# A change to a kernel

A Trainium2 kernel in raw Bass. Each change is traced through the code before it is run; then its result is given, and at the end why.

## The inputs

From the reference program:

~~~python
D_MODEL = 2048
BATCH = 1
SEQ = 256
DEPTH = 1
DEC_BATCH = 8
DEC_SEQ = 8
PAST_LEN = 2048
PAGE_SIZE = 128
ATT_HEADS = 8
HEAD_DIM = 128
D_ATT = ATT_HEADS * HEAD_DIM
D_CONV = D_MODEL - D_ATT
CONV_WIDTH = 3
DIL_PAIRS = ((128, 1), (512, 4), (2048, 16))
ATT_WINDOW = max(w for w, _ in DIL_PAIRS)
BAND_BLOCK = 128
ROPE_THETA = 10000.0
PEER_HEADS = 8
N_SUBKEYS = 128
N_EXPERTS = N_SUBKEYS * N_SUBKEYS
PEER_KEY_DIM = 256
PEER_TOPK = 16
PEER_TOKEN_BLOCK = 128
PLE_DIM = 256
DEEPNORM_ALPHA = (2.0 * DEPTH) ** 0.25
DEEPNORM_BETA = (8.0 * DEPTH) ** -0.25
LN_EPS = 1e-5
kernel_name = "hymba_dilated_conv_peer_decoder_step"
_drawn_inputs = setup_inputs
def setup_inputs(seed: int = 0) -> dict:
    key = jax.random.key(seed)
    ks = jax.random.split(key, 24)
    nrm = lambda k, shape, s: jax.random.normal(k, shape, jnp.float32) * s
    n_buf = min(ATT_WINDOW, PAST_LEN)
    d_in = 3 * D_ATT + 3 * D_CONV
    return {
        "x_prompt": nrm(ks[0], (BATCH, SEQ, D_MODEL), 1.0),
        "x_sample": nrm(ks[1], (DEC_BATCH, DEC_SEQ, D_MODEL), 1.0),
        "state_attn_k": nrm(ks[2], (DEPTH, DEC_BATCH, n_buf, ATT_HEADS, HEAD_DIM), 1.0),
        "state_attn_v": nrm(ks[3], (DEPTH, DEC_BATCH, n_buf, ATT_HEADS, HEAD_DIM), 1.0),
        "state_conv": nrm(ks[4], (DEPTH, DEC_BATCH, CONV_WIDTH - 1, D_CONV), 1.0),
        "p_prompt": nrm(ks[5], (DEPTH, BATCH, SEQ, PLE_DIM), 1.0),
        "p_sample": nrm(ks[6], (DEPTH, DEC_BATCH, DEC_SEQ, PLE_DIM), 1.0),
        "w_in": nrm(ks[7], (DEPTH, D_MODEL, d_in), D_MODEL ** -0.5),
        "w_conv": nrm(ks[8], (DEPTH, CONV_WIDTH, D_CONV), CONV_WIDTH ** -0.5),
        "w_out": nrm(ks[9], (DEPTH, D_MODEL, D_MODEL), D_MODEL ** -0.5 * DEEPNORM_BETA),
        "ln1_g": 1.0 + nrm(ks[10], (DEPTH, D_MODEL), 0.01),
        "ln1_b": nrm(ks[11], (DEPTH, D_MODEL), 0.01),
        "peer_wq": nrm(ks[12], (DEPTH, D_MODEL, PEER_HEADS * PEER_KEY_DIM), D_MODEL ** -0.5),
        "peer_subkeys": nrm(ks[13], (DEPTH, 2, N_SUBKEYS, PEER_KEY_DIM // 2), (PEER_KEY_DIM // 2) ** -0.5),
        "peer_u": nrm(ks[14], (DEPTH, N_EXPERTS, D_MODEL), D_MODEL ** -0.5),
        "peer_v": nrm(ks[15], (DEPTH, N_EXPERTS, D_MODEL), DEEPNORM_BETA),
        "ln2_g": 1.0 + nrm(ks[16], (DEPTH, D_MODEL), 0.01),
        "ln2_b": nrm(ks[17], (DEPTH, D_MODEL), 0.01),
        "ple_gate": nrm(ks[18], (DEPTH, D_MODEL, D_MODEL), D_MODEL ** -0.5),
        "ple_proj": nrm(ks[19], (DEPTH, PLE_DIM, D_MODEL), PLE_DIM ** -0.5),
    }
def setup_inputs(seed=0):
    import zlib
    import numpy as np
    out = dict(_drawn_inputs(seed))
    spreads = {}
    factors = {}
    for name, (base, spread) in spreads.items():
        noise = np.random.default_rng([zlib.crc32(name.encode()), seed]).standard_normal(out[name].shape)
        drawn = base * np.exp(spread * noise) if base else spread * noise
        out[name] = __import__('jax').numpy.asarray(drawn.astype(out[name].dtype))
    for name, factor in factors.items():
        out[name] = (out[name] * factor).astype(out[name].dtype)
    return out
~~~

## The kernel

This version passes the check below. Parts that the changes do not touch are left out, as marked.

~~~python
import concourse.bass as bass
from concourse import mybir
from contextlib import ExitStack
D = 2048
HEADS, DH = 8, 128
DA = HEADS * DH
DC = D - DA
TP, NB, NS = 256, 8, 8
TS = NB * NS
N = TS + TP
PAST = 2048
KT = D // 128
SCALE = float(DH) ** -0.5
ALPHA = 2.0 ** 0.25
EPS = 1e-5
TILES = [(0, TS), (TS, 128), (TS + 128, 128)]
PH, NK, TOPK = 8, 128, 16
NF = 2 * PH
PLE = 256
CW = 512
KP = 4
PPC = KT // KP
GA, RA = 96, 8
OLD = 16 * GA
GB, RB = 128, 4
SCOLS = GA * RA + TS + GB * RB
ZW = 2 + TP + NB * (2 + NS)
Z0 = 2 + TP
NSLOT = 8
PHASES = [("u", 1, 8), ("u", 2, 8), ("v", 1, 8), ("u", 0, 4), ("v", 2, 8), ("v", 0, 4)]
STARTS = [sum(p[2] for p in PHASES[:n]) for n in range(len(PHASES))]
BLOCKS = sum(p[2] for p in PHASES)
def decoder_step(nc, x_p, x_s, st_k, st_v, st_c, p_p, p_s, w_in, w_conv, w_out, ln1_g, ln1_b,
# ... lines 34 to 39 left out
    ALU = mybir.AluOpType
    ACT = mybir.ActivationFunctionType
    AX = mybir.AxisListType.X
    ds = bass.ds
    KB = 1024
# ... lines 45 to 49 left out
    vst = st_v.rearrange("a b n h d -> (a b) n (h d)")
    oks = o_ks.rearrange("a b n h d -> (a b) n (h d)")
    ovs = o_vs.rearrange("a b n h d -> (a b) n (h d)")
# ... lines 53 to 60 left out
    BASE = 16512
    used = []
    def at(name, shape, dt, off):
        used.append(name)
        return nc.alloc_sbuf_tensor_at(name, shape, dt, offset=BASE + off)
# ... lines 66 to 68 left out
    ka = at("keys_old", [GA, RA, DA], f32, 0)
    kb = at("keys_last", [GB, RB, DA], f32, 32 * KB)
# ... lines 71 to 78 left out
    va = at("values_old", [GA, RA, DA], f32, 48 * KB)
    vb = at("values_last", [GB, RB, DA], f32, 80 * KB)
# ... lines 81 to 86 left out
    qkv_s = at("qkv_decode", [TS, 3 * DA], f32, 96 * KB)
    qt = at("q_T", [128, HEADS, N], f32, 108 * KB)
# ... lines 89 to 93 left out
    ppt = at("prompt_probs_T", [128, 2, 3, 128], f32, 147 * KB)
    ktb = at("old_k_T", [128, 2, 512], f32, 128 * KB)
    ssm = at("decode_scores", [64, SCOLS], f32, 132 * KB)
    pta = at("probs_T_old", [GA, RA, 64], f32, 138 * KB)
    ptb = at("probs_T_last", [GB, RB, 64], f32, 140 * KB)
    ptc = at("probs_T_new", [TS, 64], f32, 141 * KB)
    qpad = at("q_padded", [128, HEADS, 64], f32, 142 * KB)
    thi = at("act_T_hi", [128, KT, N], f32r, 152 * KB)
    tlo = at("act_T_lo", [128, KT, N], f32r, 172 * KB)
    yacc = at("expert_sums", [128, 3, D], f32, 152 * KB)
    yhalf = at("expert_sums_half", [TS, D], f32, 176 * KB)
    S0 = 184 * KB
    top = at("top_values", [128, NF, TOPK], f32, S0)
    topi = at("top_keys", [128, NF, TOPK], u32, S0 + 1 * KB)
# ... lines 108 to 115 left out
    def small(name, shape, dt, size):
        n = size
        for s in shape[1:]:
            n *= s
        t = at(name, shape, dt, off[0])
        off[0] += (n + 31) // 32 * 32
        return t
    ident = small("identity", [128, 128], f32, 4)
# ... lines 124 to 127 left out
    mx = small("row_max", [128, 4], f32, 4)
# ... lines 129 to 143 left out
    ms_add = small("decode_mask_add", [64, SCOLS], bf16, 2)
    ms_mul = small("decode_mask_mul", [64, SCOLS], bf16, 2)
    mc_add = small("new_mask_add", [64, NB, TS], bf16, 2)
    mc_mul = small("new_mask_mul", [64, NB, TS], bf16, 2)
# ... lines 148 to 159 left out
    with ctx:
        PS = ctx.enter_context(nc.psum_tensor("psum", [128, 8, 512], f32))
        sem = lambda name: ctx.enter_context(nc.semaphore(name))
# ... lines 163 to 168 left out
        dstep = sem("dve_step")
# ... lines 170 to 174 left out
        s_score, s_neg, s_exp, s_prob = sem("p_scores"), sem("p_negmax"), sem("p_exp"), sem("p_probs")
        s_pT, s_pok, s_pv, s_po = sem("p_probs_T"), sem("p_probs_T_ok"), sem("p_out"), sem("p_out_copied")
        k_in, v_in, v_used = sem("keys_in"), sem("values_in"), sem("values_used")
        q_pad, kT_raw, kT_ok = sem("q_pad_ready"), sem("old_kT_psum"), sem("old_kT_copied")
        d_score, d_neg, d_exp, d_prob = sem("d_scores"), sem("d_negmax"), sem("d_exp"), sem("d_probs")
        d_pT, d_pok = sem("d_probs_T"), sem("d_probs_T_ok")
        att_ok = sem("decode_att_done")
        var_ok, std_ok = sem("ln_var_ready"), sem("ln_std_ready")
        ln_ok = sem("ln_done")
        ln1_in, ln2_in = sem("ln1_in"), sem("ln2_in")
        sc_psum, sc_ok = sem("scores_psum"), sem("scores_copied")
        g_sub, g_exp = sem("gate_logits"), sem("gate_exp")
        g_free, g_token = sem("ring_free"), sem("pool_token_done")
# ... lines 188 to 198 left out
        def rows_of(buf, t):
            return buf[0:TILES[t][1], t, :]
        block = ctx.enter_context(nc.Block())
        @block.sync
        def _(sp):
            copies = [0]
            def copy_part(src, dst, b, j):
                n = (PAST - NS) * DA // 128
                s = src[b, NS:PAST, :] if isinstance(b, int) else src[ds(b, 1), NS:PAST, :].rearrange("a n d -> (a n) d")
                o = dst[b, 0:PAST - NS, :] if isinstance(b, int) else dst[ds(b, 1), 0:PAST - NS, :].rearrange("a n d -> (a n) d")
                s = s.rearrange("n d -> (n d)").rearrange("(p m) -> p m", m=n)
                o = o.rearrange("n d -> (n d)").rearrange("(p m) -> p m", m=n)
                sp.dma_start(o[16 * j:16 * j + 16, :], s[16 * j:16 * j + 16, :]).then_inc(kvcopy, 16)
            def load_piece(view, cols, pc, k):
                slot = k % 2
                if not (isinstance(pc, int) and pc < 2):
                    sp.wait_ge(w_lo_ready, pc - 1)
                sp.dma_start(raw[:, slot, :, :], view[:, k * KP:(k + 1) * KP, cols]).then_inc(w_in_s[slot], 16)
            def load_chunks(view, col0, pc0, pairs, src=None, dst=None, b0=0, peel=False):
                if peel:
                    for h in range(2):
                        for k in range(PPC):
                            load_piece(view, slice(col0 + h * CW, col0 + (h + 1) * CW), pc0 + h * PPC + k, k)
                            copy_part(src, dst, b0, PPC * h + k)
                    col0, pc0, b0, pairs = col0 + 2 * CW, pc0 + 2 * PPC, b0 + 1, pairs - 1
                if pairs == 1:
                    for h in range(2):
                        for k in range(PPC):
                            load_piece(view, slice(col0 + h * CW, col0 + (h + 1) * CW), pc0 + h * PPC + k, k)
                            if src is not None:
                                copy_part(src, dst, b0, PPC * h + k)
                    return
                with sp.Fori(0, pairs) as i:
                    for h in range(2):
                        for k in range(PPC):
                            load_piece(view, ds(i * (2 * CW) + (col0 + h * CW), CW),
                                       i * (2 * PPC) + (pc0 + h * PPC + k), k)
                            if src is not None:
                                copy_part(src, dst, i + b0, PPC * h + k)
            sp.dma_start(ident[:, :], c_ident).then_inc(x_in, 16)
            sp.dma_start(xt[:, 1:3, :], xp_v).then_inc(x_in, 16)
            sp.dma_start(xt[0:TS, 0, :], xs_v).then_inc(x_in, 16)
            sp.dma_start(crow[:, :], st_c.rearrange("a b j d -> (a b j) d")).then_inc(c_in, 16)
            sp.dma_start(subn[:, :, :], subkeys.rearrange("a q k c -> k (a q) c")).then_inc(c_in, 16)
            for dst, src in ((cosb, c_cos), (sinb, c_sin), (mp_add, c_mp_add), (mp_mul, c_mp_mul),
                             (ms_add, c_ms_add), (ms_mul, c_ms_mul), (mc_add, c_mc_add),
                             (mc_mul, c_mc_mul), (iota, c_iota)):
                sp.dma_start(dst[...], src).then_inc(c2_in, 16)
            with nc.allow_non_contiguous_dma(reason="3072 weights, once"):
                sp.dma_start(cw[:, :, :], w_conv.rearrange("a j (f p) -> p (a j) f", p=128)).then_inc(c2_in, 16)
# ... lines 249 to 252 left out
            sp.wait_ge(rope_ok, 1)
            sp.dma_start(okp, qkv_p[:, :, DA:2 * DA]).then_inc(out_s, 16)
            sp.dma_start(ovp, qkv_p[:, :, 2 * DA:3 * DA]).then_inc(out_s, 16)
            for b in range(NB):
                sp.dma_start(oks[b, PAST - NS:PAST, :], qkv_s[b * NS:(b + 1) * NS, DA:2 * DA]).then_inc(out_s, 16)
                sp.dma_start(ovs[b, PAST - NS:PAST, :], qkv_s[b * NS:(b + 1) * NS, 2 * DA:3 * DA]).then_inc(out_s, 16)
            sp.wait_ge(zl_out, 1)
            sp.dma_start(o_cp.rearrange("a b j d -> (a b j) d"), zrows[0:2, :]).then_inc(zrow_s, 16)
            sp.dma_start(o_cs.rearrange("a b j d -> (a b j) d"), zrows[2:2 + 2 * NB, :]).then_inc(zrow_s, 16)
            sp.wait_ge(zrow_s, 32)
            def load_k(b):
                bb = ds(b, 1)
                sp.dma_start(ka[:, :, :], kst[bb, 0:OLD, :].rearrange("a (g r) d -> (a g) r d", r=16)[:, 0:RA, :]).then_inc(k_in, 16)
                sp.dma_start(kb[:, :, :], kst[bb, OLD:PAST, :].rearrange("a (g r) d -> (a g) r d", r=RB)).then_inc(k_in, 16)
            def load_v(b):
                bb = ds(b, 1)
                sp.dma_start(va[:, :, :], vst[bb, 0:OLD, :].rearrange("a (g r) d -> (a g) r d", r=16)[:, 0:RA, :]).then_inc(v_in, 16)
                sp.dma_start(vb[:, :, :], vst[bb, OLD:PAST, :].rearrange("a (g r) d -> (a g) r d", r=RB)).then_inc(v_in, 16)
            load_k(0)
            sp.wait_ge(out_s, 16 * (2 + 2 * NB))
            for j in range(8):
                copy_part(vst, ovs, 2, j)
            sp.wait_ge(s_po, HEADS)
            load_v(0)
            with sp.Fori(1, NB) as b:
                sp.wait_ge(kT_raw, b * 24)
                load_k(b)
                sp.wait_ge(v_used, b)
                load_v(b)
            sp.wait_ge(att_ok, 1)
            sp.dma_start(xt[:, 1:3, :], xp_v).then_inc(x_in, 16)
            sp.dma_start(xt[0:TS, 0, :], xs_v).then_inc(x_in, 16)
            sp.dma_start(ln1[:, 0, :], ln1_g.rearrange("a d -> (a d)").partition_broadcast(128)).then_inc(ln1_in, 16)
            sp.dma_start(ln1[:, 1, :], ln1_b.rearrange("a d -> (a d)").partition_broadcast(128)).then_inc(ln1_in, 16)
            load_chunks(wout_v, 0, 48, 2, kst, oks, 6)
            load_chunks(wq_v, 0, 64, 2, vst, ovs, 0)
            for b in range(3, 8):
                for j in range(8):
                    copy_part(vst, ovs, b, j)
            sp.dma_start(xt[TS:128, 0, :], xt[0:TS, 0, :]).then_inc(pack_in, 16)
            sp.wait_ge(sc_ok, 12)
            sp.dma_start(ln2[:, 0, :], ln2_g.rearrange("a d -> (a d)").partition_broadcast(128)).then_inc(ln2_in, 16)
            sp.dma_start(ln2[:, 1, :], ln2_b.rearrange("a d -> (a d)").partition_broadcast(128)).then_inc(ln2_in, 16)
            sp.wait_ge(pack_rd, 1)
            for n, s in enumerate([k for k, p in zip(STARTS, PHASES) if p[1] == 0]):
                for half in range(2):
                    sp.dma_start(idx_all[half * TS:(half + 1) * TS, s * TOPK:(s + 4) * TOPK],
# ... lines 300 to 315 left out
        def _(pool):
            nc.gpsimd.memset(tok[:, :], 0.0).then_inc(g_token, 1)
            def low(pc, slot):
                pool.wait_ge(w_hi_ready, pc + 1)
                nc.gpsimd.tensor_tensor(wlo[:, slot, :, :], raw[:, slot, :, :],
                                        whi[:, slot, :, :].bitcast(f32), ALU.subtract).then_inc(w_lo_ready, 1)
            def lows(first, count):
                with pool.Fori(0, count // 2) as i:
                    for slot in range(2):
                        low(i * 2 + (first + slot), slot)
# ... lines 326 to 328 left out
            def gathers(k, half, table):
                for j in range(TOPK):
                    if j % 4 == 0:
                        pool.wait_ge(g_token, k * 4 + (j // 4 + 1))
                        pool.wait_ge(idx_st, k + 1)
                        pool.wait_ge(g_free, k * TOPK + (j + 4))
                        nc.gpsimd.tensor_tensor(tok[:, :], tok[:, :], tok[:, :], ALU.add).then_inc(g_token, 1)
                    pool.indirect_dma_start(ring[:, j % NSLOT, :], None, table,
                                            bass.IndirectOffsetOnAxis(idxc[:, half, j:j + 1], 0)).then_inc(g_in[j % NSLOT], 16)
# ... lines 338 to 344 left out
        def _(act):
            A = nc.scalar.activation
            def hi(pc, slot):
                act.wait_ge(w_in_s[slot], (pc - slot) * 8 + 16)
                if not (isinstance(pc, int) and pc < 2):
                    act.wait_ge(w_used, pc - 1)
                A(whi[:, slot, :, :], raw[:, slot, :, :], ACT.Copy).then_inc(w_hi_ready, 1)
            def his(first, count):
                with act.Fori(0, count // 2) as i:
                    for slot in range(2):
                        hi(i * 2 + (first + slot), slot)
            def transposed_hi(use):
                for n in range(12):
                    t, g = divmod(n, 4)
                    c0, r = TILES[t]
                    act.wait_ge(tp_done, use * 12 + n + 1)
                    A(thi[:, 4 * g:4 * g + 4, c0:c0 + r],
                      PS[:, n % 8, :].rearrange("p (a c) -> p a c", a=4)[:, :, 0:r], ACT.Copy).then_inc(th_ready, 1)
            transposed_hi(0)
            act.wait_ge(small_T, 1)
            A(zbuf[:, :, Z0:ZW].rearrange("p f (b j) -> p f b j", b=NB)[:, :, :, 0:2],
              PS[:, 4, 0:128].rearrange("p (f b j) -> p f b j", f=8, b=NB), ACT.Copy).then_inc(small_ok, 1)
            act.wait_ge(small_T, 2)
            A(subT[:, :, :], PS[:, 5, 0:256].rearrange("p (a c) -> p a c", a=2), ACT.Copy).then_inc(small_ok, 1)
            hi(0, 0)
            hi(1, 1)
            his(2, 46)
            act.wait_ge(zl_T, 1)
            act.wait_ge(w_lo_ready, 48)
            A(zrows[:, :], PS[0:2 + 2 * NB, 0:2, :].rearrange("p a c -> p (a c)"), ACT.Copy).then_inc(zl_out, 1)
            act.wait_ge(conv_m, 1)
            A(thi[:, 8:16, TS:N], ubuf[:, :, 0:TP], ACT.Copy).then_inc(conv_hi, 1)
            for b in range(NB):
                A(thi[:, 8:16, b * NS:(b + 1) * NS], ubuf[:, :, Z0 + 10 * b:Z0 + 10 * b + NS], ACT.Copy).then_inc(conv_hi, 1)
            for j in range(16):
                act.wait_ge(qk_T, j + 1)
                dst = (qt, kt_)[j % 2]
                A(dst[:, j // 2, :], PS[:, 2 + j % 6, 0:N], ACT.Copy).then_inc(qk_ok, 1)
            for h in range(HEADS):
                e = h % 2
                act.wait_ge(s_neg, h + 1)
                A(psm[:, e, 0, :], psm[:, e, 0, :], ACT.Exp, bias=nmx[:, e, 0:1], scale=SCALE)
                A(psm[:, e, 1:3, :], psm[:, e, 1:3, :], ACT.Exp, bias=nmx[:, e, 1:2], scale=SCALE).then_inc(s_exp, 1)
                act.wait_ge(s_pT, h + 1)
                A(ppt[:, e, :, :].rearrange("p a c -> p (a c)"), PS[:, 2 + e, 0:384], ACT.Copy).then_inc(s_pok, 1)
            with act.Fori(0, NB) as b:
                for n in range(24):
                    act.wait_ge(kT_raw, b * 24 + (n + 1))
                    w = 4 * (GA if n < 16 else GB)
                    A(ktb[:, n % 2, 0:w], PS[:, 3 + n % 3, 0:w], ACT.Copy).then_inc(kT_ok, 1)
                act.wait_ge(d_neg, b + 1)
                A(ssm[:, :], ssm[:, :], ACT.Exp, bias=nmx[0:64, 0, 0:1], scale=SCALE).then_inc(d_exp, 1)
                act.wait_ge(d_pT, b + 1)
                A(pta[:, :, :].rearrange("p a c -> p (a c)"), PS[0:GA, 6, :], ACT.Copy)
                A(ptb[:, :, :].rearrange("p a c -> p (a c)"), PS[:, 7, 0:256], ACT.Copy)
                A(ptc[:, :], PS[0:TS, 7, 256:320], ACT.Copy).then_inc(d_pok, 1)
            def layer_norm_root(n):
                act.wait_ge(var_ok, n + 1)
                A(std[:, 0:1], vst_[:, :], ACT.Sqrt).then_inc(std_ok, 1)
            act.wait_ge(att_ok, 1)
            his(48, 16)
            for n in range(3):
                layer_norm_root(n)
            transposed_hi(1)
            his(64, 16)
            for n in range(12):
                act.wait_ge(sc_psum, n + 1)
                t, g = divmod(n, 4)
                r = TILES[(1, 2, 0)[t]][1]
                A(sc[0:r, (1, 2, 0)[t], 4 * g:4 * g + 4, :].rearrange("p a c -> p (a c)"),
                  PS[0:r, n % 8, :], ACT.Copy).then_inc(sc_ok, 1)
            for n, t in enumerate((1, 2, 0)):
                r = TILES[t][1]
                act.wait_ge(g_sub, n + 1)
                A(gates[0:r, t, :], gates[0:r, t, :], ACT.Exp).then_inc(g_exp, 1)
            for n, (t, w) in enumerate(((1, 128), (2, 128), (0, 64))):
                act.wait_ge(dots, n + 1)
                A(hdot[:, t, 0:w], hdot[:, t, 0:w], ACT.Gelu).then_inc(gelu_ok, 1)
            for n in range(3, 6):
                layer_norm_root(n)
            transposed_hi(2)
            for t in range(3):
                c0, r = TILES[t]
                act.wait_ge(pT_psum, t + 1)
                A(pT[:, :, c0:c0 + r], PS[:, 4 + t, 0:256].rearrange("p (a c) -> p a c", a=2)[:, :, 0:r], ACT.Copy).then_inc(pT_ok, 1)
            def sigmoids(c, bank):
                act.wait_ge(w_used, c * PPC + 84)
                if not (isinstance(c, int) and c == 0):
                    act.wait_ge(fin_ok, c)
                for t in range(3):
                    r = TILES[t][1]
                    m = A(gsig[0:r, t, :], PS[0:r, bank + t, :], ACT.Sigmoid)
                m.then_inc(sig_ok, 1)
            act.wait_ge(fold_rd, 1)
            for c in range(4):
                for k in range(PPC):
# ... lines 441 to 445 left out
        def _(dve):
            V = nc.vector
            step = [0]
            def link(ins, base=None, inc=True):
                step[0] += 1
                ins.then_inc(dstep, 1)
                dve.wait_ge(dstep, step[0] if base is None else base + step[0])
            def transposed_lo(use):
                for n in range(12):
                    t, g = divmod(n, 4)
                    c0, r = TILES[t]
                    dve.wait_ge(th_ready, use * 12 + n + 1)
                    V.tensor_tensor(tlo[:, 4 * g:4 * g + 4, c0:c0 + r],
                                    PS[:, n % 8, :].rearrange("p (a c) -> p a c", a=4)[:, :, 0:r],
                                    thi[:, 4 * g:4 * g + 4, c0:c0 + r].bitcast(f32), ALU.subtract).then_inc(tl_ready, 1)
            def prompt_out(h):
                e = h % 2
                dve.wait_ge(s_pv, h + 1)
                link(V.tensor_scalar(thi[:, h, TS:N], PS[:, 4 + e, 0:TP], 1.0, None, ALU.mult))
                V.tensor_tensor(tlo[:, h, TS:N], PS[:, 4 + e, 0:TP], thi[:, h, TS:N].bitcast(f32), ALU.subtract).then_inc(s_po, 1)
            V.memset(zbuf[:, :, 0:2], 0.0).then_inc(z_pad, 1)
            transposed_lo(0)
# ... lines 468 to 511 left out
            V.tensor_copy(zl[:, :, 2:2 + 2 * NB].rearrange("p f (b j) -> p f b j", b=NB),
                          zbuf[:, :, Z0:ZW].rearrange("p f (b j) -> p f b j", b=NB)[:, :, :, NS:NS + 2]).then_inc(zl_ready, 1)
            W2 = ZW - 2
            for j in range(3):
# ... lines 516 to 541 left out
            for h in range(HEADS):
# ... lines 543 to 547 left out
                link(V.reduce_max(mx[:, 1:2], w[:, 128:384], AX))
                V.tensor_scalar(nmx[:, e, :], mx[:, 0:2], -SCALE, None, ALU.mult).then_inc(s_neg, 1)
                dve.wait_ge(s_exp, h + 1)
                for q, (a, b) in enumerate(((0, 128), (128, 384))):
# ... lines 552 to 555 left out
                V.tensor_scalar(w[:, 0:128], w[:, 0:128], rs[:, 2:3], None, ALU.mult)
                link(V.tensor_scalar(w[:, 128:384], w[:, 128:384], rs[:, 3:4], None, ALU.mult))
                V.memset(mx[:, 3:4], 0.0).then_inc(s_prob, 1)
                if h > 0:
                    prompt_out(h - 1)
            prompt_out(HEADS - 1)
            V.memset(qpad[:, :, :], 0.0).then_inc(dstep, 1)
            step[0] += 1
            dve.wait_ge(dstep, step[0])
            base0, PER = step[0], 12
            with dve.Fori(0, NB) as b:
                step[0] = base0
                ib = b * PER
                for h in range(1):
                    pass
                q_diag = qpad[:, :, :].rearrange("p h c -> p (h c)")
                for h in range(HEADS):
                    m = V.tensor_scalar(qpad[:, h, h * NS:(h + 1) * NS], qt[:, h, ds(b * NS, NS)], 1.0, None, ALU.mult)
                V.tensor_scalar(ms_add[:, GA * RA:GA * RA + TS], mc_add[:, ds(b, 1), :].rearrange("p a c -> p (a c)"), 1.0, None, ALU.mult)
                m = V.tensor_scalar(ms_mul[:, GA * RA:GA * RA + TS], mc_mul[:, ds(b, 1), :].rearrange("p a c -> p (a c)"), 1.0, None, ALU.mult)
                link(m, ib)
                V.memset(mx[:, 2:3], 0.0).then_inc(q_pad, 1)
                dve.wait_ge(d_score, b + 1)
                V.tensor_tensor(ssm[:, 0:480], PS[0:64, 0, 0:480], ms_add[:, 0:480], ALU.add)
                V.tensor_tensor(ssm[:, 480:832], PS[0:64, 1, 0:352], ms_add[:, 480:832], ALU.add)
                link(V.tensor_tensor(ssm[:, 832:SCOLS], PS[0:64, 2, :], ms_add[:, 832:SCOLS], ALU.add), ib)
                link(V.reduce_max(mx[0:64, 0:1], ssm[:, :], AX), ib)
                V.tensor_scalar(nmx[0:64, 0, 0:1], mx[0:64, 0:1], -SCALE, None, ALU.mult).then_inc(d_neg, 1)
                dve.wait_ge(d_exp, b + 1)
                link(V.scalar_tensor_tensor(out=ssm[:, :], in0=ssm[:, :], scalar=1.0, in1=ms_mul[:, :],
                                            op0=ALU.mult, op1=ALU.mult, accum_out=rs[0:64, 0:1]), ib)
                link(V.reciprocal(rs[0:64, 1:2], rs[0:64, 0:1]), ib)
                link(V.tensor_scalar(ssm[:, :], ssm[:, :], rs[0:64, 1:2], None, ALU.mult), ib)
                V.memset(mx[:, 3:4], 0.0).then_inc(d_prob, 1)
                dve.wait_ge(v_used, b + 1)
                o = PS[:, 7, 384:448].rearrange("p (h s) -> p h s", h=HEADS)
                hi_ = thi[:, 0:8, ds(b * NS, NS)]
                link(V.tensor_scalar(hi_, o, 1.0, None, ALU.mult), ib)
                link(V.tensor_tensor(tlo[:, 0:8, ds(b * NS, NS)], o, hi_.bitcast(f32), ALU.subtract), ib)
                for _ in range(4):
                    link(V.memset(mx[:, 2:3], 0.0), ib)
            step[0] = base0 + NB * PER
            V.memset(mx[:, 0:4], 0.0).then_inc(att_ok, 1)
            dve.wait_ge(x_in, 16 * 5)
            with dve.Fori(0, 2) as i:
                for h in range(2):
                    dve.wait_ge(w_used, i * 8 + (48 + 4 * (h + 1)))
                    for t in range(3):
                        o = xt[0:TILES[t][1], t, ds(i * (2 * CW) + h * CW, CW)]
                        m = V.scalar_tensor_tensor(out=o, in0=o, scalar=ALPHA, in1=PS[0:TILES[t][1], 4 * h + t, :],
                                                   op0=ALU.mult, op1=ALU.add)
# ... lines 607 to 631 left out
            def top16(n, t):
# ... lines 633 to 672 left out
                V.tensor_tensor(g, ctop[0:r, :, :], ctop[0:r, :, 0:1].broadcast_to([r, PH, TOPK]),
                                ALU.subtract).then_inc(g_sub, 1)
                V.tensor_single_scalar(cint[0:r, 0, :, :], cidx[0:r, :, :], 4, ALU.logical_shift_right)
                link(V.tensor_single_scalar(cint[0:r, 1, :, :], cidx[0:r, :, :], 15, ALU.bitwise_and))
# ... lines 677 to 694 left out
            def stage(k, half, base=None):
                return V.tensor_scalar(idxc[:, half, :], idx_all[:, ds(k * TOPK, TOPK) if base is None else ds(base, TOPK)], 0, None, ALU.add)
# ... lines 697 to 703 left out
            stage(0, 0).then_inc(idx_st, 1)
            V.memset(mx[:, 0:1], 0.0).then_inc(g_free, NSLOT)
            for n, ((kind, t, nb), k0) in enumerate(zip(PHASES, STARTS)):
                x = xt[:, t, :]
                y = yacc[:, t, :]
                if n == 2:
                    top16(2, 0)
                    V.memset(mx[:, 1:2], 0.0).then_inc(pack_rd, 1)
                if n == 3:
                    dve.wait_ge(pack_in, 16 * 6)
                if kind == "v":
                    m = [1, 2, 0].index(t)
                    dve.wait_ge(gelu_ok, m + 1)
                    w = 128 if t else 64
                    link(V.tensor_tensor(hdot[:, t, 0:w], hdot[:, t, 0:w], gates[:, t, 0:w], ALU.mult))
                if n == 2:
                    dve.wait_ge(pack_in, 16 * 6)
                base1, PER1 = step[0], 3
                with dve.Fori(0, nb // 2) as i:
                    step[0] = base1
                    ib = i * PER1
                    if kind == "v":
                        link(V.tensor_scalar(ablk[:, :], hdot[:, t, ds(i * 32, 32)], 1.0, None, ALU.mult), ib)
                    for half in range(2):
                        k = i * 2 + (k0 + half)
                        V.tensor_scalar(idxc[:, 1 - half, :], idx_all[:, ds(i * 32 + (k0 + half + 1) * TOPK, TOPK)], 0, None, ALU.add).then_inc(idx_st, 1)
                        for j in range(TOPK):
                            g = ring[:, j % NSLOT, :]
# ... lines 732 to 737 left out
                                dve.wait_ge(g_free, k * TOPK + (NSLOT + j))
                                V.scalar_tensor_tensor(out=y, in0=g, scalar=ablk[:, c:c + 1], in1=y,
                                                       op0=ALU.mult, op1=ALU.add).then_inc(g_free, 1)
                        dve.wait_ge(g_free, k * TOPK + (NSLOT + TOPK))
                    if kind == "u":
                        link(V.tensor_scalar(hdot[:, t, ds(i * 32, 32)], hblk[:, :], 1.0, None, ALU.mult), ib)
                    while step[0] < base1 + PER1:
                        link(V.memset(mx[:, 2:3], 0.0), ib)
                step[0] = base1 + PER1 * (nb // 2)
                if kind == "u":
                    V.memset(mx[:, 3:4], 0.0).then_inc(dots, 1)
            V.memset(mx[:, 0:1], 0.0).then_inc(fold_rd, 1)
            dve.wait_ge(ln2_in, 32)
            for n, t in enumerate((1, 2, 0)):
                r = TILES[t][1]
                if t == 0:
# ... lines 754 to 778 left out
        def _(pe):
            MM, TR = nc.tensor.matmul, nc.tensor.transpose
            def transposes(use):
                for n in range(12):
                    t, g = divmod(n, 4)
                    r = TILES[t][1]
                    if n >= 8:
                        pe.wait_ge(tl_ready, use * 12 + n - 7)
                    for j in range(4):
                        m = TR(PS[:, n % 8, 128 * j:128 * j + r], xt[0:r, t, (4 * g + j) * 128:(4 * g + j + 1) * 128],
                               ident[0:r, 0:r])
                    m.then_inc(tp_done, 1)
            def split_mm(out, lhs, rhs, start, stop):
                (lh, ll), (rh, rl) = lhs, rhs
                MM(out, lh, rh, start=start, stop=False)
                MM(out, lh, rl, start=False, stop=False)
                return MM(out, ll, rh, start=False, stop=stop)
            def token_piece(pc, k, bank):
                pe.wait_ge(w_lo_ready, pc + 1)
                s = k % 2
                for kk in range(KP):
                    q = k * KP + kk
                    for t in range(3):
                        c0 = TILES[t][0]
                        m = split_mm(PS[:, bank + t, :], (thi[:, q, c0:c0 + 128], tlo[:, q, c0:c0 + 128]),
                                     (whi[:, s, kk, :], wlo[:, s, kk, :]), q == 0, q == KT - 1)
                m.then_inc(w_used, 1)
            def feature_piece(pc, k, bank):
                pe.wait_ge(w_lo_ready, pc + 1)
                s = k % 2
                for kk in range(KP):
                    q = k * KP + kk
                    for j in range(4):
                        cc = slice(j * 128, (j + 1) * 128)
                        m = split_mm(PS[:, bank + j, 0:N], (whi[:, s, kk, cc], wlo[:, s, kk, cc]),
                                     (thi[:, q, :], tlo[:, q, :]), q == 0, q == KT - 1)
                m.then_inc(w_used, 1)
            def chunks(piece, cc0, pairs, free0):
                with pe.Fori(0, pairs) as i:
                    for h in range(2):
                        for k in range(PPC):
                            if k == 0 and free0:
                                pe.wait_ge(acc_free, i * 2 + (cc0 + h - 1))
                            piece(i * 8 + (cc0 * 4 + h * 4 + k), k, 4 * h)
# ... lines 823 to 856 left out
            def prompt_scores(h):
                e = h % 2
                for t in range(2):
                    m = MM(PS[:, e, 128 * t:128 * t + 128 * (t + 1)], qt[:, h, TS + 128 * t:TS + 128 * (t + 1)],
                           kt_[:, h, TS:TS + 128 * (t + 1)], start=True, stop=True)
                m.then_inc(s_score, 1)
            prompt_scores(0)
            prompt_scores(1)
            for h in range(HEADS):
# ... lines 866 to 873 left out
                if h >= 2:
                    pe.wait_ge(s_po, h - 1)
                vals = lambda t: qkv_p[:, t, 2 * DA + h * DH:2 * DA + (h + 1) * DH]
                MM(PS[:, 4 + e, 0:128], vals(0), ppt[:, e, 0, :], start=True, stop=True)
                MM(PS[:, 4 + e, 128:256], vals(0), ppt[:, e, 1, :], start=True, stop=False)
                MM(PS[:, 4 + e, 128:256], vals(1), ppt[:, e, 2, :], start=False, stop=True).then_inc(s_pv, 1)
            pe.wait_ge(s_po, HEADS)
            with pe.Fori(0, NB) as b:
                pe.wait_ge(k_in, b * 32 + 32)
                src = lambda n, j: (ka[:, n // 2, ((n % 2) * 4 + j) * DH:((n % 2) * 4 + j + 1) * DH] if n < 16
                                    else kb[:, (n - 16) // 2, ((n % 2) * 4 + j) * DH:((n % 2) * 4 + j + 1) * DH])
                def key_transposes(n):
                    w = GA if n < 16 else GB
                    for j in range(4):
                        m = TR(PS[:, 3 + n % 3, j * w:(j + 1) * w], src(n, j), ident[0:w, 0:w])
                    m.then_inc(kT_raw, 1)
                    return m
                def key_scores(n):
                    w = GA if n < 16 else GB
                    if n < 16:
                        r = n // 2
                        o = PS[0:64, 0, r * GA:(r + 1) * GA] if r < 5 else PS[0:64, 1, (r - 5) * GA:(r - 4) * GA]
                    else:
                        r = (n - 16) // 2
                        o = PS[0:64, 2, r * GB:(r + 1) * GB]
                    for j in range(4):
                        h = (n % 2) * 4 + j
                        m = MM(o, qpad[:, h, :], ktb[:, n % 2, j * w:(j + 1) * w], start=(h == 0), stop=(h == 7))
                    return m
                key_transposes(0)
                key_transposes(1)
                pe.wait_ge(q_pad, b + 1)
                for n in range(24):
                    pe.wait_ge(kT_ok, b * 24 + (n + 1))
                    key_scores(n)
                    if n + 2 < 24:
                        key_transposes(n + 2)
                    elif n == 22:
                        pass
                for h in range(HEADS):
                    m = MM(PS[0:64, 1, 288:352], qpad[:, h, :], kt_[:, h, 0:TS], start=(h == 0), stop=(h == 7))
                m.then_inc(d_score, 1)
                pe.wait_ge(d_prob, b + 1)
                MM(PS[0:GA, 6, 0:64], ssm[:, 0:GA], ident[0:64, 0:64], start=True, stop=True)
                for r in range(1, RA):
                    TR(PS[0:GA, 6, r * 64:(r + 1) * 64], ssm[:, r * GA:(r + 1) * GA], ident[0:64, 0:64])
                for r in range(RB):
                    TR(PS[:, 7, r * 64:(r + 1) * 64], ssm[:, 832 + r * GB:832 + (r + 1) * GB], ident[0:64, 0:64])
                TR(PS[0:TS, 7, 256:320], ssm[:, 768:832], ident[0:64, 0:64]).then_inc(d_pT, 1)
                pe.wait_ge(d_pok, b + 1)
                pe.wait_ge(v_in, b * 32 + 32)
                for h in range(HEADS):
                    hc = slice(h * DH, (h + 1) * DH)
                    o = PS[:, 7, 384 + h * NS:384 + (h + 1) * NS]
                    qc = slice(h * NS, (h + 1) * NS)
                    for r in range(RA):
                        MM(o, va[:, r, hc], pta[:, r, qc], start=(r == 0), stop=False)
                    for r in range(RB):
                        MM(o, vb[:, r, hc], ptb[:, r, qc], start=False, stop=False)
                    m = MM(o, qkv_s[:, 2 * DA + h * DH:2 * DA + (h + 1) * DH], ptc[:, qc], start=False, stop=True)
                m.then_inc(v_used, 1)
            pe.wait_ge(att_ok, 1)
            for h in range(2):
                for k in range(PPC):
                    token_piece(48 + h * 4 + k, k, 4 * h)
            for h in range(2):
                pe.wait_ge(acc_free, 13 + h)
                for k in range(PPC):
# ... lines 942 to 983 left out
def _rope_tables():
# ... lines 985 to 995 left out
    return cos, sin
def _branches(dist, ok=True):
    n = 0
    for w, d in ((128, 1), (512, 4), (2048, 16)):
        n = n + ((dist >= 0) & (dist <= w) & (dist % d == 0) & ok).astype(int)
    return n
# ... lines 1002 to 1018 left out
_INS = ["x_prompt", "x_sample", "state_attn_k", "state_attn_v", "state_conv", "p_prompt", "p_sample",
        "w_in", "w_conv", "w_out", "ln1_g", "ln1_b", "peer_wq", "peer_subkeys", "peer_u", "peer_v",
        "ln2_g", "ln2_b", "ple_gate", "ple_proj"]
_OUTS = [(1, TP, D), (NB, NS, D), (1, 1, TP, HEADS, DH), (1, 1, TP, HEADS, DH), (1, 1, 2, DC),
         (1, NB, PAST, HEADS, DH), (1, NB, PAST, HEADS, DH), (1, NB, 2, DC)]
def kernel(**inputs):
# ... lines 1025 to 1030 left out
    def give(name, a):
        a = _np.ascontiguousarray(a)
        arrays[name] = a
        args.append(nc.dram_tensor(name, a.shape, _mybir.dt.from_np(a.dtype), kind="ExternalInput").ap())
# ... lines 1035 to 1037 left out
    consts = [_np.eye(128, dtype=_np.float32), cos, sin, *_masks(),
              _np.tile(_np.arange(TOPK, dtype=_np.float32), (128, 1))]
    for i, a in enumerate(consts):
        give(f"const_{i}", a)
    for i, shape in enumerate(_OUTS):
        args.append(nc.dram_tensor(f"out_{i}", shape, _mybir.dt.float32, kind="ExternalOutput").ap())
# ... lines 1044 to 1047 left out
~~~

## The check

Each version is built for the chip and then run in the instruction-level simulator with its race detector on. The run must end, and the outputs must be finite and agree with the reference within bounds. A version can fail by a data race, a semaphore race, a deadlock, NaN or inf, wrong values, a read of memory that it has not written, or a refusal by the build. The simulator fills memory that was never written with NaN and refuses most reads of bytes that still belong to an earlier tile.

## Change 1, to the kernel above

~~~diff
--- before.py
+++ after.py
@@ -98,6 +98,7 @@
     ptb = at("probs_T_last", [GB, RB, 64], f32, 140 * KB)
     ptc = at("probs_T_new", [TS, 64], f32, 141 * KB)
     qpad = at("q_padded", [128, HEADS, 64], f32, 142 * KB)
+    osb = at("decode_out", [128, 2 * DH], f32, 144 * KB)
     thi = at("act_T_hi", [128, KT, N], f32r, 152 * KB)
     tlo = at("act_T_lo", [128, KT, N], f32r, 172 * KB)
     yacc = at("expert_sums", [128, 3, D], f32, 152 * KB)
@@ -178,6 +179,7 @@
         q_pad, kT_raw, kT_ok = sem("q_pad_ready"), sem("old_kT_psum"), sem("old_kT_copied")
         d_score, d_neg, d_exp, d_prob = sem("d_scores"), sem("d_negmax"), sem("d_exp"), sem("d_probs")
         d_pT, d_pok = sem("d_probs_T"), sem("d_probs_T_ok")
+        d_out, d_oT = sem("d_out_copied"), sem("d_out_T")
         att_ok = sem("decode_att_done")
         var_ok, std_ok = sem("ln_var_ready"), sem("ln_std_ready")
         ln_ok = sem("ln_done")
@@ -270,15 +272,21 @@
                 sp.dma_start(vb[:, :, :], vst[bb, OLD:PAST, :].rearrange("a (g r) d -> (a g) r d", r=RB)).then_inc(v_in, 16)
             load_k(0)
             sp.wait_ge(out_s, 16 * (2 + 2 * NB))
-            for j in range(8):
-                copy_part(vst, ovs, 2, j)
             sp.wait_ge(s_po, HEADS)
             load_v(0)
-            with sp.Fori(1, NB) as b:
-                sp.wait_ge(kT_raw, b * 24)
-                load_k(b)
+            sp.wait_ge(kT_raw, 24)
+            load_k(1)
+            with sp.Fori(1, NB - 1) as b:
+                sp.wait_ge(kT_raw, b * 24 + 24)
+                load_k(b + 1)
+                for j in range(4):
+                    copy_part(vst, ovs, b + 1, j)
                 sp.wait_ge(v_used, b)
                 load_v(b)
+                for j in range(4, 8):
+                    copy_part(vst, ovs, b + 1, j)
+            sp.wait_ge(v_used, NB - 1)
+            load_v(NB - 1)
             sp.wait_ge(att_ok, 1)
             sp.dma_start(xt[:, 1:3, :], xp_v).then_inc(x_in, 16)
             sp.dma_start(xt[0:TS, 0, :], xs_v).then_inc(x_in, 16)
@@ -286,9 +294,6 @@
             sp.dma_start(ln1[:, 1, :], ln1_b.rearrange("a d -> (a d)").partition_broadcast(128)).then_inc(ln1_in, 16)
             load_chunks(wout_v, 0, 48, 2, kst, oks, 6)
             load_chunks(wq_v, 0, 64, 2, vst, ovs, 0)
-            for b in range(3, 8):
-                for j in range(8):
-                    copy_part(vst, ovs, b, j)
             sp.dma_start(xt[TS:128, 0, :], xt[0:TS, 0, :]).then_inc(pack_in, 16)
             sp.wait_ge(sc_ok, 12)
             sp.dma_start(ln2[:, 0, :], ln2_g.rearrange("a d -> (a d)").partition_broadcast(128)).then_inc(ln2_in, 16)
@@ -387,17 +392,33 @@
                 A(psm[:, e, 1:3, :], psm[:, e, 1:3, :], ACT.Exp, bias=nmx[:, e, 1:2], scale=SCALE).then_inc(s_exp, 1)
                 act.wait_ge(s_pT, h + 1)
                 A(ppt[:, e, :, :].rearrange("p a c -> p (a c)"), PS[:, 2 + e, 0:384], ACT.Copy).then_inc(s_pok, 1)
-            with act.Fori(0, NB) as b:
+            def key_copies(b):
                 for n in range(24):
                     act.wait_ge(kT_raw, b * 24 + (n + 1))
                     w = 4 * (GA if n < 16 else GB)
-                    A(ktb[:, n % 2, 0:w], PS[:, 3 + n % 3, 0:w], ACT.Copy).then_inc(kT_ok, 1)
+                    A(ktb[:, n % 2, 0:w], PS[:, 3 + n % 2, 0:w], ACT.Copy).then_inc(kT_ok, 1)
+            def exps(b):
                 act.wait_ge(d_neg, b + 1)
                 A(ssm[:, :], ssm[:, :], ACT.Exp, bias=nmx[0:64, 0, 0:1], scale=SCALE).then_inc(d_exp, 1)
+            def prob_copies(b):
                 act.wait_ge(d_pT, b + 1)
                 A(pta[:, :, :].rearrange("p a c -> p (a c)"), PS[0:GA, 6, :], ACT.Copy)
                 A(ptb[:, :, :].rearrange("p a c -> p (a c)"), PS[:, 7, 0:256], ACT.Copy)
                 A(ptc[:, :], PS[0:TS, 7, 256:320], ACT.Copy).then_inc(d_pok, 1)
+            def out_copies(b):
+                act.wait_ge(v_used, b + 1)
+                for i in range(4):
+                    m = A(osb[32 * i:32 * i + 16, :], PS[32 * i:32 * i + 16, 5, 0:256], ACT.Copy)
+                m.then_inc(d_out, 1)
+            key_copies(0)
+            exps(0)
+            with act.Fori(1, NB) as b:
+                key_copies(b)
+                prob_copies(b - 1)
+                exps(b)
+                out_copies(b - 1)
+            prob_copies(NB - 1)
+            out_copies(NB - 1)
             def layer_norm_root(n):
                 act.wait_ge(var_ok, n + 1)
                 A(std[:, 0:1], vst_[:, :], ACT.Sqrt).then_inc(std_ok, 1)
@@ -559,23 +580,22 @@
                 if h > 0:
                     prompt_out(h - 1)
             prompt_out(HEADS - 1)
-            V.memset(qpad[:, :, :], 0.0).then_inc(dstep, 1)
-            step[0] += 1
-            dve.wait_ge(dstep, step[0])
-            base0, PER = step[0], 12
-            with dve.Fori(0, NB) as b:
-                step[0] = base0
-                ib = b * PER
-                for h in range(1):
-                    pass
-                q_diag = qpad[:, :, :].rearrange("p h c -> p (h c)")
+            V.memset(osb[:, :], 0.0)
+            link(V.memset(qpad[:, :, :], 0.0))
+            def pad_queries(b, ib):
+                col = slice(b * NS, (b + 1) * NS) if isinstance(b, int) else ds(b * NS, NS)
+                bb = slice(b, b + 1) if isinstance(b, int) else ds(b, 1)
                 for h in range(HEADS):
-                    m = V.tensor_scalar(qpad[:, h, h * NS:(h + 1) * NS], qt[:, h, ds(b * NS, NS)], 1.0, None, ALU.mult)
-                V.tensor_scalar(ms_add[:, GA * RA:GA * RA + TS], mc_add[:, ds(b, 1), :].rearrange("p a c -> p (a c)"), 1.0, None, ALU.mult)
-                m = V.tensor_scalar(ms_mul[:, GA * RA:GA * RA + TS], mc_mul[:, ds(b, 1), :].rearrange("p a c -> p (a c)"), 1.0, None, ALU.mult)
+                    V.tensor_scalar(qpad[:, h, h * NS:(h + 1) * NS], qt[:, h, col], 1.0, None, ALU.mult)
+                for m_, c_ in ((ms_add, mc_add), (ms_mul, mc_mul)):
+                    m = V.tensor_scalar(m_[:, GA * RA:GA * RA + TS], c_[:, bb, :].rearrange("p a c -> p (a c)"),
+                                        1.0, None, ALU.mult)
                 link(m, ib)
                 V.memset(mx[:, 2:3], 0.0).then_inc(q_pad, 1)
+            def softmax(b, ib):
                 dve.wait_ge(d_score, b + 1)
+                if not isinstance(b, int):
+                    dve.wait_ge(d_pT, b)
                 V.tensor_tensor(ssm[:, 0:480], PS[0:64, 0, 0:480], ms_add[:, 0:480], ALU.add)
                 V.tensor_tensor(ssm[:, 480:832], PS[0:64, 1, 0:352], ms_add[:, 480:832], ALU.add)
                 link(V.tensor_tensor(ssm[:, 832:SCOLS], PS[0:64, 2, :], ms_add[:, 832:SCOLS], ALU.add), ib)
@@ -587,14 +607,26 @@
                 link(V.reciprocal(rs[0:64, 1:2], rs[0:64, 0:1]), ib)
                 link(V.tensor_scalar(ssm[:, :], ssm[:, :], rs[0:64, 1:2], None, ALU.mult), ib)
                 V.memset(mx[:, 3:4], 0.0).then_inc(d_prob, 1)
-                dve.wait_ge(v_used, b + 1)
-                o = PS[:, 7, 384:448].rearrange("p (h s) -> p h s", h=HEADS)
-                hi_ = thi[:, 0:8, ds(b * NS, NS)]
+            def decode_out(b, ib):
+                dve.wait_ge(d_oT, b + 1)
+                col = slice(b * NS, (b + 1) * NS) if isinstance(b, int) else ds(b * NS, NS)
+                o = PS[:, 7, 384:448].rearrange("p (g i s) -> p i g s", g=2, s=NS)
+                hi_ = thi[:, 0:8, col].rearrange("p (i g) s -> p i g s", i=4)
+                lo_ = tlo[:, 0:8, col].rearrange("p (i g) s -> p i g s", i=4)
                 link(V.tensor_scalar(hi_, o, 1.0, None, ALU.mult), ib)
-                link(V.tensor_tensor(tlo[:, 0:8, ds(b * NS, NS)], o, hi_.bitcast(f32), ALU.subtract), ib)
-                for _ in range(4):
-                    link(V.memset(mx[:, 2:3], 0.0), ib)
-            step[0] = base0 + NB * PER
+                link(V.tensor_tensor(lo_, o, hi_.bitcast(f32), ALU.subtract), ib)
+            pad_queries(0, None)
+            softmax(0, None)
+            base0, PER = step[0], 8
+            with dve.Fori(1, NB) as b:
+                step[0] = base0
+                ib = (b - 1) * PER
+                pad_queries(b, ib)
+                softmax(b, ib)
+                decode_out(b - 1, ib)
+                assert step[0] == base0 + PER
+            step[0] = base0 + (NB - 1) * PER
+            decode_out(NB - 1, None)
             V.memset(mx[:, 0:4], 0.0).then_inc(att_ok, 1)
             dve.wait_ge(x_in, 16 * 5)
             with dve.Fori(0, 2) as i:
@@ -718,7 +750,7 @@
                     link(V.tensor_tensor(hdot[:, t, 0:w], hdot[:, t, 0:w], gates[:, t, 0:w], ALU.mult))
                 if n == 2:
                     dve.wait_ge(pack_in, 16 * 6)
-                base1, PER1 = step[0], 3
+                base1, PER1 = step[0], 1
                 with dve.Fori(0, nb // 2) as i:
                     step[0] = base1
                     ib = i * PER1
@@ -741,8 +773,7 @@
                         dve.wait_ge(g_free, k * TOPK + (NSLOT + TOPK))
                     if kind == "u":
                         link(V.tensor_scalar(hdot[:, t, ds(i * 32, 32)], hblk[:, :], 1.0, None, ALU.mult), ib)
-                    while step[0] < base1 + PER1:
-                        link(V.memset(mx[:, 2:3], 0.0), ib)
+                    assert step[0] == base1 + PER1
                 step[0] = base1 + PER1 * (nb // 2)
                 if kind == "u":
                     V.memset(mx[:, 3:4], 0.0).then_inc(dots, 1)
@@ -878,28 +909,26 @@
                 MM(PS[:, 4 + e, 128:256], vals(0), ppt[:, e, 1, :], start=True, stop=False)
                 MM(PS[:, 4 + e, 128:256], vals(1), ppt[:, e, 2, :], start=False, stop=True).then_inc(s_pv, 1)
             pe.wait_ge(s_po, HEADS)
-            with pe.Fori(0, NB) as b:
+            def key_transposes(n):
+                w = GA if n < 16 else GB
+                for j in range(4):
+                    hc = slice(((n % 2) * 4 + j) * DH, ((n % 2) * 4 + j + 1) * DH)
+                    src = ka[:, n // 2, hc] if n < 16 else kb[:, (n - 16) // 2, hc]
+                    m = TR(PS[:, 3 + n % 2, j * w:(j + 1) * w], src, ident[0:w, 0:w])
+                m.then_inc(kT_raw, 1)
+            def key_scores(n):
+                w = GA if n < 16 else GB
+                if n < 16:
+                    r = n // 2
+                    o = PS[0:64, 0, r * GA:(r + 1) * GA] if r < 5 else PS[0:64, 1, (r - 5) * GA:(r - 4) * GA]
+                else:
+                    r = (n - 16) // 2
+                    o = PS[0:64, 2, r * GB:(r + 1) * GB]
+                for j in range(4):
+                    h = (n % 2) * 4 + j
+                    MM(o, qpad[:, h, :], ktb[:, n % 2, j * w:(j + 1) * w], start=(h == 0), stop=(h == 7))
+            def batch_scores(b):
                 pe.wait_ge(k_in, b * 32 + 32)
-                src = lambda n, j: (ka[:, n // 2, ((n % 2) * 4 + j) * DH:((n % 2) * 4 + j + 1) * DH] if n < 16
-                                    else kb[:, (n - 16) // 2, ((n % 2) * 4 + j) * DH:((n % 2) * 4 + j + 1) * DH])
-                def key_transposes(n):
-                    w = GA if n < 16 else GB
-                    for j in range(4):
-                        m = TR(PS[:, 3 + n % 3, j * w:(j + 1) * w], src(n, j), ident[0:w, 0:w])
-                    m.then_inc(kT_raw, 1)
-                    return m
-                def key_scores(n):
-                    w = GA if n < 16 else GB
-                    if n < 16:
-                        r = n // 2
-                        o = PS[0:64, 0, r * GA:(r + 1) * GA] if r < 5 else PS[0:64, 1, (r - 5) * GA:(r - 4) * GA]
-                    else:
-                        r = (n - 16) // 2
-                        o = PS[0:64, 2, r * GB:(r + 1) * GB]
-                    for j in range(4):
-                        h = (n % 2) * 4 + j
-                        m = MM(o, qpad[:, h, :], ktb[:, n % 2, j * w:(j + 1) * w], start=(h == 0), stop=(h == 7))
-                    return m
                 key_transposes(0)
                 key_transposes(1)
                 pe.wait_ge(q_pad, b + 1)
@@ -908,11 +937,10 @@
                     key_scores(n)
                     if n + 2 < 24:
                         key_transposes(n + 2)
-                    elif n == 22:
-                        pass
                 for h in range(HEADS):
                     m = MM(PS[0:64, 1, 288:352], qpad[:, h, :], kt_[:, h, 0:TS], start=(h == 0), stop=(h == 7))
                 m.then_inc(d_score, 1)
+            def batch_outputs(b):
                 pe.wait_ge(d_prob, b + 1)
                 MM(PS[0:GA, 6, 0:64], ssm[:, 0:GA], ident[0:64, 0:64], start=True, stop=True)
                 for r in range(1, RA):
@@ -922,16 +950,25 @@
                 TR(PS[0:TS, 7, 256:320], ssm[:, 768:832], ident[0:64, 0:64]).then_inc(d_pT, 1)
                 pe.wait_ge(d_pok, b + 1)
                 pe.wait_ge(v_in, b * 32 + 32)
-                for h in range(HEADS):
-                    hc = slice(h * DH, (h + 1) * DH)
-                    o = PS[:, 7, 384 + h * NS:384 + (h + 1) * NS]
-                    qc = slice(h * NS, (h + 1) * NS)
-                    for r in range(RA):
-                        MM(o, va[:, r, hc], pta[:, r, qc], start=(r == 0), stop=False)
-                    for r in range(RB):
-                        MM(o, vb[:, r, hc], ptb[:, r, qc], start=False, stop=False)
-                    m = MM(o, qkv_s[:, 2 * DA + h * DH:2 * DA + (h + 1) * DH], ptc[:, qc], start=False, stop=True)
+                tiles = ([(pta[:, r, :], va[:, r, :]) for r in range(RA)] +
+                         [(ptb[:, r, :], vb[:, r, :]) for r in range(RB)] +
+                         [(ptc[:, :], qkv_s[:, 2 * DA:3 * DA])])
+                for n, (p, v) in enumerate(tiles):
+                    for i in range(4):
+                        m = MM(PS[32 * i:32 * i + 16, 5, 0:256], p[:, 16 * i:16 * i + 16],
+                               v[:, 256 * i:256 * (i + 1)], start=(n == 0), stop=(n == len(tiles) - 1))
                 m.then_inc(v_used, 1)
+                pe.wait_ge(d_out, b + 1)
+                picks = ident[:, :].rearrange("p (i x) -> p i x", i=4)
+                for g in range(2):
+                    m = MM(PS[:, 7, 384 + 32 * g:416 + 32 * g], osb[:, g * DH:(g + 1) * DH],
+                           picks[:, :, g * NS:(g + 1) * NS], start=True, stop=True)
+                m.then_inc(d_oT, 1)
+            batch_scores(0)
+            with pe.Fori(1, NB) as b:
+                batch_scores(b)
+                batch_outputs(b - 1)
+            batch_outputs(NB - 1)
             pe.wait_ge(att_ok, 1)
             for h in range(2):
                 for k in range(PPC):
~~~

### Trace

**1. The diff, hunk by hunk.**
- New SBUF tensor `osb`, [128, 256] f32, at 144 KB.
- New semaphores `d_out`, `d_oT`.
- SP: value copies for batches 2..7 move into the attention loop, and `load_k`/`load_v` are re-indexed.
- ACT: loop split into `key_copies`, `exps`, `prob_copies`, `out_copies`, skewed by one batch; key PSUM banks become 3 and 4.
- DVE: `pad_queries`, `softmax`, `decode_out`, skewed; `PER` 12 to 8; pad memsets removed.
- DVE expert loop: `PER1` 3 to 1.
- PE: `batch_scores`, `batch_outputs`, skewed; the output goes to four partition groups of bank 5, then by matmul with `picks` to bank 7, columns 384:448.

**2. Space for `osb`.** It takes 1 KiB, 144 to 145 KB. `qpad` is 8·64·4 = 2048 bytes, ending at 144 KB, and `ppt` starts at 147 KB. Declarations between are left out, so an overlap with an earlier phase's tensor is possible. The prompt loop is over by then: `V.memset(osb[:, :], 0.0)` follows `prompt_out(HEADS - 1)`, which waits `s_pv` 8, raised by PE after its prompt transposes. Prompt tensors are therefore finished with. What else lies there is not printed.

**3. SP loads.** Is `ka` overwritten early? `load_k(1)` waits `kT_raw` 24, all of batch 0's transposes. At b=1, `kT_raw` 48 precedes `load_k(2)`; at b=6, 168 precedes `load_k(7)`. `load_v(b)` waits `v_used` b, so batch b-1 has read `va`. The last one waits 7. PE reaches `v_used` b in its trip b, after `batch_scores(b)`, whose keys SP loaded a trip earlier, so no cycle arises. The copies number 6·8 = 48, as before (8 + 40).

**4. Key banks 3 and 4.** `key_transposes(n + 2)` writes the bank that n used, after `pe.wait_ge(kT_ok, b * 24 + (n + 1))`. At a batch start, n=0 reuses bank 3 of n=22, whose `kT_ok` was awaited. ACT rewrites `ktb[:, n % 2]` for n+2 only after `kT_raw` for n+2, issued behind `key_scores(n)`; the Trainium skill's TensorE page has matmuls completing in program order. Before batch 0, `s_po` 8 covers DVE's reads of banks 4 and 5. This closes.

**5. Score banks and `ssm`.** Does `batch_scores(1)` write bank 0 while DVE reads batch 0? It waits `q_pad` 2, raised by `pad_queries(1)` after the linked adds of `softmax(0)`. `qpad` itself is rewritten after `d_score` 1. `softmax(1)` overwrites `ssm` after `dve.wait_ge(d_pT, b)` with b=1, so batch 0's transposes are done. At b=7 it waits 7. `pta` is refilled after `d_pT`, behind the previous batch's output matmuls on PE. All ordered.

**6. Deadlock in the skew.** First trip: PE runs scores 0, scores 1, then outputs 0, waiting `d_prob` 1 (given by `softmax(0)`), `d_pok` 1 (ACT after `key_copies(1)`), and `d_out` 1. ACT gets there after `exps(1)`, needing `d_neg` 2, which needs `d_score` 2 and `d_pT` 1, both already raised. DVE then waits `d_oT` 1. Trip 7 has the same shape, and the epilogue runs on `d_prob` 8, `d_pok` 8, `d_out` 8. No cycle.

**7. Step counts.** `pad_queries` links once, `softmax` five times (add, max, masked product, reciprocal, scale), `decode_out` twice: 8 = `PER`. The peeled batch 0 uses six, in `base0`. In the expert loop each kind shows one link, matching `PER1` 1; the omitted lines are guarded by the assert.

**8. Output arithmetic.** Group i multiplies probability columns 16i..16i+15, heads 2i and 2i+1, by value columns 256i..256i+255. Row 32i+8g+s, columns 128g.., is head 2i+g. `picks` selects ident column 32i+8g+s, landing at column 384+32g+8i+s. DVE reads `(g i s)` into `(i g) s`. Correct. The unused rows of `osb` are zero from the memset, which precedes `q_pad` 1 on DVE, so no NaN enters.

**9. Legality and accumulation.** Outputs start at partitions 0, 32, 64, 96, the column-tile positions the skill lists. The four groups interleave in bank 5, but per the PSUM page `first_mm` clears one bank by the quadrants written, so distinct quadrants stay independent. ACT reads bank 5 after `v_used`; PE rewrites it only after `d_out`. The DVE patterns have three free dimensions. Nothing printed refuses them.

**10. Bank 7: can PE rewrite it while DVE reads the previous output?** The writes are
`TR(PS[:, 7, r * 64:(r + 1) * 64], ...)` and `MM(PS[:, 7, 384 + 32 * g:416 + 32 * g], ...)`.
The reads are both links of `decode_out`, from `PS[:, 7, 384:448]`. The old loop finished its read before the next trip's `q_pad`.

First trips: DVE trip 1 does `softmax(1)`, then `decode_out(0)`. `d_prob` 2 is raised before `decode_out(0)`, so it does not protect the read. But PE must pass `batch_scores(2)`, waiting `q_pad` 3, raised by `pad_queries(2)`, after the linked `decode_out(0)`. Ordered. Middle trip b=4: `batch_outputs(4)` comes in PE's trip 5 behind `q_pad` 6, which follows `decode_out(3)`. Ordered.

**11. The last trip.** DVE trip 7: `pad_queries(7)` raises `q_pad` 8, `softmax(7)` raises `d_prob` 8, then `decode_out(6)` waits `d_oT` 7 and reads bank 7. PE trip 7: `batch_scores(7)`, `batch_outputs(6)` raises `d_oT` 7. Next comes the peeled `batch_outputs(NB - 1)` with no `batch_scores` before it.

Its waits are `d_prob` 8, raised before `decode_out(6)`; `d_pok` 8, from ACT on `d_pT` 8; `v_in` 256, from SP on `v_used` 7; and `d_out` 8, from ACT on `v_used` 8. None depends on `decode_out(6)`.

So after `d_oT` 7, PE goes through bank 6 to the bank 7 transposes while DVE may still be doing its two reads of bank 7. The PSUM page counts a TensorE write against a VectorE read of one bank and quadrant as a collision even at other columns. Later the `picks` matmuls of batch 7 overwrite the very bytes 384:448, likewise without an ordering wait. DVE's next signal to PE is `att_ok`, beyond all this. Nothing closes it.

**12. Weighing.** The arithmetic, counts and waits of the steady state hold. The fault is certain as a missing order: the peeled last output lacks the `q_pad` wait that protected bank 7 in trips 1 to 6. Values would probably still be right under likely timing, so a data race on PSUM bank 7 is expected to be reported first. The main residual doubt is the unseen layout around 144 KB.

Verdict before the run: it fails with a data race (chance of passing: 8 in 100).

### Result

The version failed with a data race.

~~~text
PsumBankConflict: PSUM bank conflict (core 0): DVE READ(psum) and the earlier PE WRITE(psum) both use PSUM bank 7, partitions 0-31, and nothing orders them: the earlier instruction is PE instruction #4276 and engine DVE is only synchronized with PE instructions through #4263.
Prior Instruction I-6861 :  PE Matmult out=[dt.float32@psum_set+3840:[[4096, 64], [1, 64]]] in=[dt.float32@identity_97_set:[[128, 64], [1, 64]], dt.float32@decode_scores_79_set+768:[[1344, 64], [1, 64]]] start_tensor_calc=True stop_tensor_calc=True is_transpose=True tile_size=(64, 64) tile_position=(0, 0)  update:S[d_probs_T]++1
Current Instruction I-3120 : DVE TensorScalarPtr out=[dt.float32r@act_T_hi_85_set:R[DVE_tmp_3118][[5120, 128], [320, 8], [1, 8]]] in=[dt.float32@psum_set+3968:[[4096, 128], [8, 4], [32, 2], [1, 8]], 1] op0=AluOpType.mult reverse0=False op1=AluOpType.bypass reverse1=False apply_transpose=False is_tensor_scalar_addr=False is_scalar_tensor_tensor=False is_tensor_tensor_scan=False negate_second_output=False  update:S[dve_step]++1
~~~

## Trying a fix

Step 11 found it: the PE transpose at psum+3840, bank 7 column 256, is the peeled `batch_outputs(NB - 1)`; the DVE read at +3968 is `decode_out(6)`. #4276 lies exactly that batch's 13 transposes past #4263. The epilogue needs a signal sent after this read.

~~~diff
--- before.py
+++ after.py
@@ -627,4 +627,5 @@
                 assert step[0] == base0 + PER
             step[0] = base0 + (NB - 1) * PER
+            V.memset(mx[:, 2:3], 0.0).then_inc(q_pad, 1)
             decode_out(NB - 1, None)
             V.memset(mx[:, 0:4], 0.0).then_inc(att_ok, 1)
@@ -969,4 +970,5 @@
                 batch_scores(b)
                 batch_outputs(b - 1)
+            pe.wait_ge(q_pad, NB + 1)
             batch_outputs(NB - 1)
             pe.wait_ge(att_ok, 1)
~~~

The ninth `q_pad` follows both linked reads of `decode_out(6)`, so PE reaches bank 7 only afterwards; ACT's `prob_copies(7)` is ordered through `d_pT` 8 too. `decode_out(6)` needs only `d_oT` 7, raised before the new wait, so no deadlock. PE has passed `q_pad` 8 before `d_oT` 7, so the extra increment does not race. `dstep` counts stay the same. Later risk is `PER1` 1 in the expert loop and layout left out. Chance of passing: 86 in 100.

The patched version passed the check.

The pass confirms that PE's wait on the ninth `q_pad` orders the last bank 7 writes behind both reads of `decode_out(6)`; the patched version was not run on a chip. It cures the fault and undoes no part of the change. It gives up one overlap: the last batch's bank 6 writes now wait as well. Of the "13 transposes" named before the patch, 12 are `TR` calls; the first is `MM(PS[0:GA, 6, 0:64], ...)`, a plain matmul by the identity.

## Why change 1 failed

The Trainium skill's PSUM page gives the rule: a TensorE write and a VectorE read in one bank and quadrant at the same time collide even at different columns. Before the change DVE read batch b's output in trip b, so the `d_prob` of the next batch already followed that read, for the last batch too. A chip run whose accesses overlap would raise the error and may read wrong data.

The trace in hindsight. Step 11 decided it: its four waits are all reachable without `decode_out(6)`. Step 10 rightly cleared the earlier trips, through `q_pad` 3 and `q_pad` 6, but its list of the bank 7 writes is short by `TR(PS[0:TS, 7, 256:320], ...)`, the write that the message names; the "bank 7 transposes" of step 11 take it in. Steps 3, 7 and 8 hold on a recount: 48 value copies, `kT_raw` 168 at b=6, eight links per trip, head 2i+g at column 384+32g+8i+s.

Step 2 rested on left-out declarations around 144 KB, and step 7 partly on left-out expert-loop lines. The patched version keeps `osb` there and `PER1` 1, and it passed, so both doubts are settled for this check.

To carry over. When a loop is skewed and its last stage peeled, list which waits the stage got only through the neighbouring stage in the loop body, and check that the peeled call still waits for the last reader of each buffer it writes, in PSUM of each bank and quadrant.
